# A change to a kernel

A Trainium2 kernel in raw Bass. Each change is traced through the code before it is run; then its result is given, and at the end why.

## The inputs

From the reference program:

~~~python
D_MODEL = 2048
BATCH = 1
SEQ = 256
DEPTH = 1
HEAD_DIM = 64
NSA_WIDTH = D_MODEL // 2
NSA_HEADS = NSA_WIDTH // HEAD_DIM
NSA_KV_HEADS = NSA_HEADS // 4
NSA_KV_WIDTH = NSA_KV_HEADS * HEAD_DIM
CMP_BLOCK = 32
CMP_STRIDE = 16
CMP_HIDDEN = 4 * HEAD_DIM
SEL_BLOCK = 64
SEL_TOPK = 16
WINDOW = 512
Q_BLOCK = 128
SEL_FORCE = 1.0e4
MLSTM_WIDTH = D_MODEL // 4
MLSTM_HEADS = 4
MLSTM_HEAD_DIM = MLSTM_WIDTH // MLSTM_HEADS
MLSTM_CHUNK = 64
MLSTM_CONV = 4
CONV_CHANNELS = D_MODEL // 4
CONV_WIDTH = 31
MIX_WIDTH = NSA_WIDTH + MLSTM_WIDTH + CONV_CHANNELS
IN_SPLITS = (NSA_WIDTH, NSA_KV_WIDTH, NSA_KV_WIDTH, NSA_KV_WIDTH, NSA_KV_WIDTH, NSA_KV_WIDTH, NSA_KV_WIDTH, 3 * NSA_HEADS, MLSTM_WIDTH, MLSTM_WIDTH, MLSTM_WIDTH, MLSTM_WIDTH, MLSTM_HEADS, MLSTM_HEADS, 2 * CONV_CHANNELS)
IN_WIDTH = sum(IN_SPLITS)
N_GROUPS = 4
EXPERTS_PER_GROUP = 8
N_EXPERTS = N_GROUPS * EXPERTS_PER_GROUP
EXPERT_HIDDEN = D_MODEL // 4
TOP_K_INNER = 2
MOE_BLOCK = 128
NORM_EPS = 1e-6
~~~

The reference program's inputs, by name, type and shape:

~~~text
x: float32 [1, 256, 2048]
attn_norm_g: float32 [1, 2048]
w_in: float32 [1, 2048, 5688]
cmp_pos_k: float32 [1, 32, 64]
cmp_w1_k: float32 [1, 2048, 256]
cmp_w2_k: float32 [1, 256, 64]
cmp_pos_v: float32 [1, 32, 64]
cmp_w1_v: float32 [1, 2048, 256]
cmp_w2_v: float32 [1, 256, 64]
nsa_out_g: float32 [1, 1024]
mlstm_conv_w: float32 [1, 4, 1024]
mlstm_conv_b: float32 [1, 1024]
mlstm_i_bias: float32 [1, 4]
mlstm_f_bias: float32 [1, 4]
mlstm_out_g: float32 [1, 512]
conv_w: float32 [1, 31, 512]
conv_b: float32 [1, 512]
conv_ln_g: float32 [1, 512]
conv_ln_b: float32 [1, 512]
w_out: float32 [1, 2048, 2048]
ffn_norm_g: float32 [1, 2048]
router_w_group: float32 [1, 2048, 4]
router_b_group: float32 [1, 4]
router_w_expert: float32 [1, 2048, 32]
router_b_expert: float32 [1, 4, 8]
expert_w_gate: float32 [1, 32, 2048, 512]
expert_w_up: float32 [1, 32, 2048, 512]
expert_w_down: float32 [1, 32, 512, 2048]
final_norm_g: float32 [2048]
~~~

## The kernel

This version passes the check below. Parts that the changes do not touch are left out, as marked.

~~~python
from contextlib import ExitStack
import concourse.bass as bass
import numpy as np
from concourse import mybir
F32 = mybir.dt.float32
I32 = mybir.dt.int32
ALU = mybir.AluOpType
ACT = mybir.ActivationFunctionType
AX = mybir.AxisListType.X
P = 128
T = 256
TT = T // P
D = 2048
DK = D // P
DH = 64
HEADS, GROUPS, HPG = 16, 4, 4
CMP_N, CMP_J = 15, 16
ML_H, ML_D = 4, 128
CT = 4
TAPS, ML_TAPS = 31, 4
EPS, LN_EPS = 1e-6, 1e-5
NEG = -1.0e30
E, EG, EI = 32, 4, 8
SLOTS = 64
# ... lines 25 to 66 stand in the diff
SMALL = WIDTH["gate"] + WIDTH["mi"] + WIDTH["mf"]
SLABS = ["cg0", "cg1", "ca0", "ca1", "mq0", "mq1", "mk0", "mk1", "small", "kc0", "vc0", "ks0", "kw0",
         "w1k", "w1v", "vs0", "q0", "q1", "q2", "q3", "vw0", "mv0", "mv1", "mo0", "mo1"]
def projection_units():
    units = []
    for n, name in enumerate(SLABS):
        part, s = (name, 0) if name in ("small", "w1k", "w1v") else (name[:-1], int(name[-1]))
        if part in ("small", "mv", "mo", "vs", "vw"):
            units += [(n, part, "rows", s, t) for t in range(TT)]
        elif part in ("w1k", "w1v"):
            if part == "w1v":
                units.append((n, part, "hidden", 0, 0))
        elif part == "q":
            if s % 2:
                units += [(n, part, "heads", s // 2, i) for i in range(HPG)]
        else:
            units += [(n, part, "columns", s, i) for i in range(2)]
# ... lines 84 to 105 left out
PLACED = [16 * sum(CHUNK_DMAS[h % CHUNKS] for h in range(g + 1) if SLOT_OF[h] == SLOT_OF[g]) for g in range(E * CHUNKS)]
# ... lines 107 to 127 left out
PAIRS_BY = [sum(len(b) for b in BLOCKS_OF[:s]) for s in range(len(STEPS) + 1)]
TILES_BY = [sum(2 * HPG * (t + 1) for p, t in STEPS[:s]) for s in range(len(STEPS) + 1)]
LATE_STEPS = (len(UNITS) - LATE) * DK
SLOPES = [2.0 ** (-8.0 * (h + 1) / HEADS) for h in range(HEADS)]
def build(nc, x, attn_norm_g, w_in, cmp_pos_k, cmp_w1_k, cmp_w2_k, cmp_pos_v, cmp_w1_v, cmp_w2_v, nsa_out_g,
# ... lines 133 to 135 left out
    with ExitStack() as ctx:
# ... lines 137 to 140 left out
        PS = ctx.enter_context(nc.psum_tensor("PS", [P, 8, 512], F32))
        ring = sb("ring", [P, RING, DK, 256])
        x1 = sb("x1", [P, TT, D])
        ident = sb("ident", [P, P])
        ones = sb("ones", [P, P])
        upto = sb("upto", [P, P])
        before = sb("before", [P, P])
# ... lines 148 to 151 left out
        slot_id = sb("slot_id", [P, SLOTS])
# ... lines 153 to 160 left out
        mix = mb("mix", [P, DK, T])
# ... lines 162 to 165 left out
        hT = mb("hT", [P, DK, T])
        nsa_q = mb("nsa_q", [P, 8, T])
# ... lines 168 to 202 left out
        Y2 = sb("Y2", [P, 2, D])
# ... lines 204 to 206 left out
        selw = sb("selw", [P, TT, 256])
        SW = sb("SW", [P, 2, T])
        Hs = sb("Hs", [P, 512])
        sg = sb("sg", [P, 4, SLOTS])
        hTe = sb("hTe", [P, 4, SLOTS])
        fin_g = sb("fin_g", [P, D])
# ... lines 213 to 216 left out
        wgt = sb("wgt", [P, TT, E])
        rank_p = sb("rank_p", [P, TT, NV])
        wgt_p = sb("wgt_p", [P, TT, NV])
        rw_t = sb("rw_t", [E, 2 * TT, P])
        perm = sb("perm", [E, NV])
        sort_k = sb("sort_k", [E, 3, NV])
        order_i = sb("order_i", [1, NV], I32)
        sort_c = sb("sort_c", [E, 3])
        SORT_MUL, SORT_TIE, SORT_ADD = (sort_c[:, i:i + 1] for i in range(3))
        rank_at = sb("rank_at", [E, NV])
        width_at = sb("width_at", [E, NV])
        twin_off = sb("twin_off", [P, NV])
        ovt = sb("ovt", [E, 7])
        own = sb("own", [E, 3, BLOCKS])
        blk_f = sb("blk_f", [P, 3 * BLOCKS])
        blk_i = sb("blk_i", [1, 3 * BLOCKS + 1], I32)
        blk_n = sb("blk_n", [1, 1])
# ... lines 234 to 240 stand in the diff
        small_loaded = sem("small_loaded")
        w2_loaded = sem("w2_loaded")
        bias_loaded = sem("bias_loaded")
        router_loaded = sem("router_loaded")
        gain_loaded = sem("gain_loaded")
        fing_loaded = sem("fing_loaded")
        w_loaded = [sem(f"w_loaded{s}") for s in range(RING)]
        spare_loaded = sem("spare_loaded")
        aside_loaded = sem("aside_loaded")
        e_loaded = w_loaded + [spare_loaded, aside_loaded]
        const_step = sem("const_step")
        consts_ready = sem("consts_ready")
        ssq_ready = sem("ssq_ready")
        rstd_root = sem("rstd_root")
        par_turned = sem("par_turned")
        par_saved = sem("par_saved")
        rstd_diag = sem("rstd_diag")
# ... lines 258 to 348 left out
        g_saved = sem("g_saved")
# ... lines 350 to 357 left out
        sw_saved = sem("sw_saved")
        sc_filled = sem("sc_filled")
        sc_added = sem("sc_added")
# ... lines 361 to 364 left out
        ov_act = sem("ov_act")
# ... lines 366 to 384 left out
        def halves_of(slot):
            if slot == SPARE:
                return spare_halves
            if slot == ASIDE:
                return aside_halves
# ... lines 390 to 405 left out
        for first, _ in OUT_SLOTS:
            slot_total[first] += 16 * OUT_DMAS
            out_at.append(slot_total[first])
        @block.sync
        def _(sp):
# ... lines 411 to 429 left out
            for m, pair in enumerate(OUT_SLOTS):
# ... lines 431 to 437 left out
                for half, s in enumerate(pair):
                    cols = slice(512 * m + 256 * half, 512 * m + 256 * half + 256)
                    for p in range(2):
                        for g in range(2):
                            sp.dma_start(ring[64 * g:64 * g + 64, s, 4 * p:4 * p + 4, :],
                                         wo_heads[p, g, :, :, cols]).then_inc(w_loaded[pair[0]], 16)
                    sp.dma_start(ring[:, s, 8:16, :], wo_rest[:, :, cols]).then_inc(w_loaded[pair[0]], 16)
# ... lines 445 to 451 left out
            for c in range(CHUNKS):
                sp.wait_ge(out_done, TT * [2, 2, 3, 3, 4, 4][c])
                load_chunk(E - STATIC, 0, c)
            sp.wait_ge(xn_ready, 4 * TT)
            for n in range(1, STATIC):
                for c in range(CHUNKS):
                    load_chunk(E - STATIC + n, n, c)
            sp.wait_ge(order_ready, 1)
            for n in range(STATIC, E):
# ... lines 461 to 480 left out
            for t in range(TT):
                for cols in range(2):
                    sp.wait_ge(fin_ready[2 * t + cols], 1)
                    sp.dma_start(out[0, t * P:(t + 1) * P, 1024 * cols:1024 * (cols + 1)],
                                 x1[:, t, 1024 * cols:1024 * (cols + 1)]).then_inc(stored, 16)
            sp.wait_ge(stored, 16 * 2 * TT)
        @block.gpsimd
        def _(pool):
            done = [0]
            def step(ins):
                done[0] += 1
                ins.then_inc(const_step, 1)
                pool.wait_ge(const_step, done[0])
            def triangle(tile, base, fill, col, row, op=ALU.is_ge):
                step(pool.affine_select(out=tile, in_=tile, compare_op=op, fill=fill, base=base,
                                        pattern=[[col, tile.shape[1]]], channel_multiplier=row))
            step(pool.memset(ident[:, :], 0.0))
            triangle(ident[:, :], 0, 1.0, -1, 1, ALU.not_equal)
# ... lines 499 to 523 left out
            step(pool.iota(slot_id[:, :], [[1, SLOTS]], base=0, channel_multiplier=0,
# ... lines 525 to 531 left out
            pool.iota(slot_1[:, :], [[1, SLOTS]], base=1, channel_multiplier=0,
                      allow_small_or_imprecise_dtypes=True).then_inc(slots_ready, 1)
            step(pool.memset(SORT_MUL, 32.0))
            triangle(SORT_MUL, E - STATIC - 1, 0.0, 0, -1)
            step(pool.iota(SORT_TIE, [[0, 1]], base=E, channel_multiplier=-1, allow_small_or_imprecise_dtypes=True))
            triangle(SORT_TIE, E - STATIC - 1, -1.0, 0, -1)
            step(pool.iota(SORT_ADD, [[0, 1]], base=STATIC - E, channel_multiplier=1,
                           allow_small_or_imprecise_dtypes=True))
            triangle(SORT_ADD, STATIC - E, 0.0, 0, 1)
            v = 0
            while v < NV:
                n = 1
                while v + n < NV and RANK_AT[v + n] == RANK_AT[v] + n:
                    n += 1
                step(pool.iota(rank_at[:, v:v + n], [[1, n]], base=RANK_AT[v], channel_multiplier=0,
                               allow_small_or_imprecise_dtypes=True))
                v += n
            step(pool.memset(width_at[:, :], float(SLOTS)))
            for v in range(NV):
                if WIDTH_AT[v] != SLOTS and (v == 0 or WIDTH_AT[v - 1] == SLOTS):
                    n = next((m for m in range(v, NV) if WIDTH_AT[m] == SLOTS), NV)
                    step(pool.memset(width_at[:, v:n], 32.0))
            step(pool.memset(twin_off[:, :], 0.0))
            pool.memset(twin_off[:, TWIN + 1:TWIN + 2], -float(SLOTS)).then_inc(slots_ready, 1)
        @block.tensor
        def _(pe):
# ... lines 558 to 561 left out
            def turn_input(f, t):
                for k in (2 * f, 2 * f + 1):
                    mm = pe.transpose(PS[:, 2 + f % 6, (k % 2) * T + t * P:(k % 2) * T + (t + 1) * P],
                                      x1[:, t, k * P:(k + 1) * P], ident[:, :])
# ... lines 566 to 573 left out
            pe.transpose(PS[:, 0, 0:PAR_ROWS], prow[0:PAR_ROWS, :], ident[0:PAR_ROWS, 0:PAR_ROWS])
            pe.transpose(PS[:, 1, 0:TAP_ROWS], trow[0:TAP_ROWS, :], ident[0:TAP_ROWS, 0:TAP_ROWS])\
# ... lines 576 to 578 left out
            pe.matmul(PS[:, 1, 0:T], ones[:, :], diag[:, 0, 0:T], start=True, stop=True).then_inc(rstd_spread, 1)
            for _ in range(4):
                pe.matmul(PS[:, 0, 0:T], ones[:, :], diag[:, 0, 0:T], start=True, stop=True)
# ... lines 582 to 597 left out
            def ln_mean():
                pe.wait_ge(conv_step, TAPS * CT)
                for c in range(CT):
                    mm = pe.matmul(PS[:, 5, 0:T], av_ln, cacc[:, c, :], start=(c == 0), stop=(c == CT - 1))
                mm.then_inc(ln_sum, 1)
            @piece
            def ln_square():
                pe.wait_ge(ln_cen, 1)
                for c in range(CT):
                    mm = pe.matmul(PS[:, 6, 0:T], av_ln, tmp[:, c, :], start=(c == 0), stop=(c == CT - 1))
# ... lines 608 to 615 left out
            def mlstm_scores():
# ... lines 617 to 619 left out
                for h in range(ML_H):
                    pe.matmul(PS[:, 4 + h, 0:P], mqk[:, h, 0:P], mqk[:, 4 + h, 0:P], start=True, stop=True)
                    pe.matmul(PS[:, 4 + h, P:3 * P], mqk[:, h, P:T], mqk[:, 4 + h, :], start=True, stop=True)\
                        .then_inc(qk_done, 1)
            @piece
            def mlstm_turn():
                pe.wait_ge(cmp_saved, 1)
                for h in range(ML_H):
                    pe.wait_ge(s_ready, h + 1)
                    for i in range(3):
                        mm = pe.transpose(PS[:, 4 + h, i * P:(i + 1) * P], gmb[:, h, i, :], ident[:, :])
                    mm.then_inc(s_turned, 1)
            @piece
            def mlstm_values():
                pe.wait_ge(unit_saved, units_with("mv"))
                pe.wait_ge(biased, TILES_BY[-1])
                for h in range(ML_H):
                    pe.wait_ge(sT_ready, h + 1)
                    v, b, c = slice(h * ML_D, (h + 1) * ML_D), 2 + h // 2, h % 2 * T
                    pe.matmul(PS[:, b, c:c + P], gmb[:, h, 0, :], mv[:, 0, v], start=True, stop=True)
                    pe.matmul(PS[:, b, c + P:c + T], gmb[:, h, 1, :], mv[:, 0, v], start=True, stop=False)
                    pe.matmul(PS[:, b, c + P:c + T], gmb[:, h, 2, :], mv[:, 1, v], start=False, stop=True)\
                        .then_inc(num_done, 1)
            @piece
            def mlstm_columns():
                pe.wait_ge(hm_norm, 1)
                for h in range(ML_H):
                    for t in range(TT):
                        c = h % 2 * T + t * P
                        mm = pe.transpose(PS[:, 2 + h // 2, c:c + P], mo[:, t, h * ML_D:(h + 1) * ML_D], ident[:, :])
                    mm.then_inc(hm_turned, 1)
            @piece
            def hidden_columns():
                pe.wait_ge(unit_saved, units_with("w1v"))
                pe.wait_ge(s_ready, ML_H)
                for k in range(2):
                    mm = pe.transpose(PS[:, 4, k * P:(k + 1) * P], hid[:, k * P:(k + 1) * P], ident[:, :])
# ... lines 657 to 672 left out
            def project(u):
# ... lines 674 to 685 left out
                for k in range(DK):
                    if u == 0:
                        pe.wait_ge(hT_ready, k + 1)
                    if kind == "rows":
                        cols = SMALL if part == "small" else 256
                        dst, lhs, rhs = b[:, 0:cols], hT[:, k, i * P:(i + 1) * P], w[:, k, 0:cols]
                    elif kind == "heads":
                        for g in range(2):
                            mm = pe.matmul(b[64 * g:64 * g + 64, 0:T],
# ... lines 695 to 702 left out
                    else:
                        dst, lhs, rhs = b[:, 0:T], w[:, k, i * P:(i + 1) * P], hT[:, k, :]
                    mm = pe.matmul(dst, lhs, rhs, start=(k == 0), stop=(k == DK - 1))
                mm.then_inc(unit_done, 1)
            for u in range(LATE):
                project(u)
                for piece in BETWEEN_PE.get(u, []):
# ... lines 710 to 727 left out
            def scores(s, steps):
                p, t = STEPS[s]
                for i in range(HPG):
                    for c0, c1 in ((0, 272), (272, 528))[:t + 1]:
                        if pairs[0]:
                            pe.wait_ge(biased, 2 * pairs[0])
                        for g in range(2):
                            rows = slice(64 * g, 64 * g + 64)
                            mm = pe.matmul(PS[:, 2 + g, 0:c1 - c0], nsa_q[rows, 4 * p + i, t * P:(t + 1) * P],
                                           keys[rows, p, c0:c1], start=True, stop=True)
# ... lines 738 to 740 left out
            def turned(s, j):
                br, k = BLOCKS_OF[s][j]
                for g in range(2):
# ... lines 744 to 746 left out
                    for i in range(HPG):
                        if br < 2:
                            mm = pe.transpose(PS[:, 4 + g, i * P:(i + 1) * P],
                                              sc[s % 2][:, g, i, br, k * P:(k + 1) * P], ident[:, :])
                        else:
                            mm = pe.transpose(PS[0:16, 4 + g, i * P:(i + 1) * P], sc_c[:, s % 2, g, i, :],
                                              ident[:, :])
# ... lines 754 to 779 left out
            def out_part(v, features, first, last):
# ... lines 781 to 783 left out
                for k in features:
                    if k in (0, 4):
                        pe.wait_ge(attn_out, HPG * (STEPS.index((k // 4, t)) + 1))
                    mm = pe.matmul(PS[:, v, :], mix[:, k, t * P:(t + 1) * P], ring[:, a:b + 1:b - a, k, :],
                                   start=(first and k == features[0]), stop=(last and k == features[-1]))
                if last:
                    mm.then_inc(out_done, 1)
            conv_f, ml_f, head_f = list(range(12, 16)), list(range(8, 12)), list(range(8))
# ... lines 792 to 817 left out
            def turn_chunk(m):
                pe.wait_ge(out_added, TT * (m + 1))
                for f in range(2):
# ... lines 821 to 824 left out
                    for j in (2 * f, 2 * f + 1):
                        for t in range(TT):
                            mm = pe.transpose(PS[:, 2 + f, (j % 2) * T + t * P:(j % 2) * T + (t + 1) * P],
                                              x1[:, t, 512 * m + j:512 * (m + 1):4], ident[:, :])
# ... lines 829 to 864 left out
            def sort_turn():
                pe.wait_ge(wgt_ready, 1)
                for j, table in enumerate((rank, wgt)):
                    for t in range(TT):
                        mm = pe.transpose(PS[0:E, 5, (2 * j + t) * P:(2 * j + t + 1) * P], table[:, t, :], ident[:, :])
                mm.then_inc(sort_turned, 1)
            def sort_spreads():
                pe.wait_ge(sort_ready, 1)
                for j in range(2 * TT):
                    pe.matmul(PS[:, 4, 64 * j:64 * j + NV], rw_t[:, j, :], perm[:, :], start=True, stop=True)
                pe.matmul(PS[0:1, 4, 256:256 + NV], row_id[:, :], perm[:, :], start=True, stop=True)\
# ... lines 876 to 884 left out
            def gather(q, f):
                n = 8 * q + f
                if n >= 2:
                    pe.wait_ge(g_saved, n - 1)
                width = sum(QUADS[q])
                for k in (2 * f, 2 * f + 1):
                    for t in range(TT):
                        mm = pe.matmul(PS[:, 6 + f % 2, (k % 2) * 256:(k % 2) * 256 + width], xn[:, t, k, :],
                                       sel[:, t, 0:width], start=(t == 0), stop=(t == TT - 1))
                mm.then_inc(g_filled, 1)
            def gate_up(c, column=0, width=SLOTS, slot=None):
                w = [half.rearrange("p (j n) -> p j n", j=4)
                     for half in halves_of(CHUNK_SLOT[c] if slot is None else slot)]
                for j in range(4):
                    for u in range(2):
                        mm = pe.matmul(PS[64 * u:64 * u + width, 0, :], XG[:, 4 * c + j, column:column + width],
                                       w[u][:, j, :], start=(c == 0 and j == 0), stop=(c == 3 and j == 3))
                return mm
            def hidden_turn():
                for k in range(4):
                    mm = pe.transpose(PS[:, 1, k * P:(k + 1) * P], Hs[:, k * P:(k + 1) * P], ident[:, :])
                return mm
            def down(c, width=SLOTS, slot=None):
                slot = CHUNK_SLOT[c] if slot is None else slot
                w = (spare[:, :] if slot == SPARE else ring_flat[:, slot, :]).rearrange("p (j n) -> p j n", j=2)
                for j in range(2):
                    k = 2 * (c - 4) + j
                    for b in range(2):
                        for half in range(2):
                            mm = pe.matmul(PS[64 * half:64 * half + width, 2 + b, :], hTe[:, k, 0:width],
                                           w[:, j, half * 1024 + b * 512:half * 1024 + (b + 1) * 512],
                                           start=(k == 0), stop=(k == 3))
                return mm
            turns = [0]
            def scatter(n, blocks=(0, 1)):
                at, buf, t, cols = ADDS[n]
                if 0 in blocks:
                    pe.wait_ge(y_saved_a, filled_by(n))
                    pe.wait_ge(y_saved_d, filled_by(n))
# ... lines 924 to 932 stand in the diff
                q = STEP[s][0]
                n = ADDS_AT[s][-1] + 1 if ADDS_AT[s] else 0
# ... lines 935 to 944 stand in the diff
                g = CHUNKS * LOAD[s] + c
                pe.wait_ge(e_loaded[SLOT_OF[g]], PLACED[g] + (slot_total + [0, 0])[SLOT_OF[g]])
                return SLOT_OF[g]
            def gate_ups(s, c):
                mm = gate_up(c, column_of(s), WIDTH_AT[s], chunk_here(s, c))
                if s != TWIN:
                    mm.then_inc(w_used[c], 1)
                elif c == 3:
                    mm.then_inc(twin_gate, 1)
            def turned_hidden(s):
                n = ADDS_AT[s]
                if len(n) == 2:
                    scatter(n[0])
                elif n:
                    scatter(n[0], (0,))
                pe.wait_ge(h_saved, s + 1)
# ... lines 961 to 966 left out
                    scatter(n[0], (1,))
            def downs(s):
                pe.wait_ge(hid_ready, s + 1)
                if s:
                    pe.wait_ge(y_saved_a, s)
                    pe.wait_ge(y_saved_d, s)
                for c in range(4, 6):
                    mm = down(c, WIDTH_AT[s], chunk_here(s, c))
                    if s != TWIN:
                        mm.then_inc(w_used[c], 1)
                    elif c == 5:
                        mm.then_inc(twin_down, 1)
            def first_gate_ups(q):
                s = FIRST[q]
                if q == 0:
                    keep_warm(7, 1, 8)
# ... lines 983 to 989 stand in the diff
                    pe.wait_ge(g_saved, 8 * q + 2 * c + 2)
                    gate_ups(s, c)
                    if q == 0 and c == 0:
                        sort_turn()
                    if q == 0 and c == 1:
                        sort_spreads()
                    if q == 0 and c == 2:
                        block_lists()
                    for f in range(2 * c + 3, min(2 * c + 5, 8)):
                        gather(q, f)
                    if q == 0 and c == 1:
                        block_starts()
            def whole_step(s):
                if STEP[s][1]:
                    for c in range(4):
# ... lines 1005 to 1016 stand in the diff
                            gate_ups(s, c)
                        turned_hidden(s)
                        for c in range(4):
                            gate_ups(s + 1, c)
                        downs(s)
                        turned_hidden(s + 1)
                        downs(s + 1)
                    elif s != TWIN + 1:
                        whole_step(s)
            wanted = pe.value_load(blk_i[0:1, 3 * BLOCKS:3 * BLOCKS + 1], min_val=0, max_val=BLOCKS)
            with pe.If(wanted > 0):
                with pe.Fori(0, BLOCKS) as b:
                    with pe.If(wanted > b):
                        pe.wait_ge(ov_sel, b + 1)
                        pe.wait_ge(sc_added, NG - 4)
                        pe.wait_ge(y_saved_a, NV)
                        pe.wait_ge(y_saved_d, NV)
                        for f in range(8):
                            if f >= 2:
                                pe.wait_ge(ov_act, b * OV_ACT + (f - 1))
                            for k in (2 * f, 2 * f + 1):
                                for t in range(TT):
                                    mm = pe.matmul(PS[:, 6 + f % 2, (k % 2) * 256:(k % 2) * 256 + SLOTS],
                                                   xn[:, t, k, :], sel[:, t, 0:SLOTS],
                                                   start=(t == 0), stop=(t == TT - 1))
                            mm.then_inc(ov_pe, 1)
                        for t in range(TT):
                            if t == 0:
                                pe.wait_ge(ov_act, b * OV_ACT + 7)
                            mm = pe.transpose(PS[:, 6, t * P:(t + 1) * P], selw[:, t, 0:P], ident[:, :])
                        mm.then_inc(ov_pe, 1)
                        pe.wait_ge(ov_act, b * OV_ACT + 8)
# ... lines 1049 to 1052 left out
                        pe.wait_ge(ov_act, b * OV_ACT + 10)
# ... lines 1054 to 1060 left out
                        pe.wait_ge(ov_act, b * OV_ACT + 13)
                        for i in range(4):
                            t, cols = i // 2, i % 2
                            if i >= 2:
                                pe.wait_ge(ov_dve, b * OV_DVE + i)
                            for c in range(2):
                                mm = pe.matmul(PS[:, OV_BANK[i] + c, :], SW[0:SLOTS, OV_BUF, t * P:(t + 1) * P],
                                               Y2[0:SLOTS, OV_BUF, (2 * cols + c) * 512:(2 * cols + c + 1) * 512],
# ... lines 1069 to 1076 left out
            for n in ADDS_AT[NV]:
                scatter(n)
        @block.scalar
        def _(act):
            def load_rows(dst, src, done=par_loaded):
                act.dma_start(dst, src).then_inc(done, 16)
# ... lines 1083 to 1138 left out
            def ln_std():
                act.wait_ge(ln_sq, 1)
                act.activation(pT[:, 0, 0:T], PS[:, 6, 0:T], ACT.Sqrt, bias=LN_EPS_C).then_inc(ln_root, 1)
# ... lines 1142 to 1157 left out
            def mlstm_saves():
                act.wait_ge(den_ready, 1)
                for h in range(ML_H):
                    act.wait_ge(s_turned, h + 1)
                    act.activation(gmb[:, h, :, :], PS[:, 4 + h, 0:3 * P].rearrange("p (a b) -> p a b", a=3), ACT.Copy)\
# ... lines 1163 to 1169 left out
            def mlstm_result():
                for h in range(ML_H):
                    act.wait_ge(hm_turned, h + 1)
                    act.activation(mix[:, 8 + h, :], PS[:, 2 + h // 2, h % 2 * T:h % 2 * T + T], ACT.Copy,
                                   scale=par[:, PAR["ml_g"] + h:PAR["ml_g"] + h + 1]).then_inc(hm_out, 1)
            @piece
            def hidden_save():
                act.wait_ge(hid_turned, 1)
                act.activation(hid[:, 256:512], PS[:, 4, 0:256], ACT.Copy).then_inc(hidT_ready, 1)
            @piece
            def compressed_save():
                act.wait_ge(cmp_done, 1)
                for half in range(2):
                    src = PS[64 * half:64 * half + 64, 5, 0:60].rearrange("d (p g n) -> d p g n", p=2, g=2)
                    step(act.activation(keys[64 * half:64 * half + 64, :, 0:CMP_N], src[:, :, half, :], ACT.Copy))
                act.activation(vcs[0:CMP_N, :, :], PS[0:CMP_N, 6, 0:256].rearrange("n (g d) -> n g d", g=GROUPS),
                               ACT.Copy).then_inc(cmp_saved, 1)
            def save_unit(u):
                n, part, kind, s, i = UNITS[u]
                b = PS[:, unit_bank(u), 0:256]
                f, scale, c = ACT.Copy, 1.0, 2 * s + i
# ... lines 1191 to 1196 left out
                elif part == "small":
                    b = b[:, 0:SMALL]
                    step(act.activation(gates[:, i, 0:48], b[:, 0:48], ACT.Sigmoid, bias=ZERO_C))
                    return act.activation(gates[:, i, 48:56], b[:, 48:56], ACT.Copy)
# ... lines 1201 to 1217 left out
                if f == ACT.Copy:
                    return act.activation(dst, b, f, scale=scale)
                return act.activation(dst, b, f, bias=ZERO_C[0:b.shape[0]] if part != "w1v" else small_c[64:124, 3:4])
            for u in range(LATE):
# ... lines 1222 to 1225 left out
                for name in BETWEEN_ACT.get(u, []):
# ... lines 1227 to 1248 left out
            def turned_saves(s, j):
                br, k = BLOCKS_OF[s][j]
                n = PAIRS_BY[s] + j
                rows = P if br < 2 else 16
                for g in range(2):
# ... lines 1254 to 1256 left out
                    act.activation(pT_of[n % 2][0:rows, g, :], PS[0:rows, 4 + g, :], ACT.Copy).then_inc(pT_ready, 1)
            def head_saves(s):
                p, t = STEPS[s]
                act.wait_ge(pv_done, PAIRS_BY[s + 1])
                act.activation(mix[:, 4 * p:4 * p + 4, t * P:(t + 1) * P],
                               PS[:, 6 + s % 2, :].rearrange("d (i q) -> d i q", i=HPG), ACT.Copy).then_inc(o_saved, 1)
# ... lines 1263 to 1291 left out
            load_rows(fin_g[:, :], ffn_norm_g[0].partition_broadcast(P), gain_loaded)
            def copy_chunk(m):
                for f in range(2 * m, 2 * m + 2):
                    act.wait_ge(xn_turned, f + 1)
                    act.activation(xnT[:, 2 * f:2 * f + 2, :], PS[:, 2 + f % 2, :].rearrange("p (k n) -> p k n", k=2),
                                   ACT.Copy).then_inc(xnT_ready, 1)
            for v in range(4 * TT):
                if v == 6:
                    for done in range(3):
                        copy_chunk(done)
                m, t = OUT_ORDER[v]
                act.wait_ge(out_added, v + 1)
                if v:
                    act.wait_ge(ffn_ssq, v)
                act.activation(Hs[:, :], x1[:, t, m * 512:(m + 1) * 512], ACT.Square,
                               bias=ZERO_C, accum_out=ssq[:, t, m:m + 1]).then_inc(ffn_ssq, 1)
            act.wait_ge(ffn_summed, 1)
            act.activation(st[:, 8:10], st[:, 6:8], ACT.Sqrt, bias=EPS_C, scale=1.0 / D).then_inc(ffn_root, 1)
            copy_chunk(3)
            act.wait_ge(route_max, 1)
            act.activation(rt[:, 10, :], rt[:, 9, :], ACT.Exp, bias=ZERO_C).then_inc(route_exp, 1)
            act.activation(ro[:, 7, :, 0:EG], ro[:, 6, :, 0:EG], ACT.Exp, bias=ZERO_C).then_inc(route_exp, 1)
            def save_gather(f, width):
                act.activation(XG[:, 2 * f:2 * f + 2, 0:width],
                               PS[:, 6 + f % 2, :].rearrange("p (k n) -> p k n", k=2)[:, :, 0:width],
                               ACT.Copy).then_inc(g_saved if width > SLOTS else ov_act, 1)
            HT = PS[:, 1, :].rearrange("p (k n) -> p k n", k=4)
            def hidden(s):
                if s == TWIN:
                    act.wait_ge(twin_gate, 1)
                else:
                    act.wait_ge(w_used[3], LOAD[s] + 1)
                act.activation(Hs[:, :], PS[:, 0, :], ACT.Copy).then_inc(h_saved, 1)
            def gated(s):
                act.wait_ge(h_turned_e, s + 1)
                if s:
                    act.wait_ge(hid_ready, s)
                act.activation(sg[:, :, 0:WIDTH_AT[s]], HT[:, :, 0:WIDTH_AT[s]], ACT.Silu, bias=ZERO_C)\
                    .then_inc(silu_done, 1)
            def result(s):
                if s == TWIN:
                    act.wait_ge(twin_down, 1)
                else:
                    act.wait_ge(w_used[5], LOAD[s] + 1)
                buf, r = place_of(s)
                act.activation(Y2[r:r + WIDTH_AT[s], buf, 0:1024],
# ... lines 1338 to 1348 stand in the diff
                    for f in range(8):
                        act.wait_ge(g_filled, 8 * q + f + 1)
                        save_gather(f, sum(QUADS[q]))
                if s != TWIN + 1:
                    hidden(s)
                gated(s)
# ... lines 1355 to 1361 stand in the diff
            act.wait_ge(blocks_ready, 3)
            wanted = act.value_load(blk_i[0:1, 3 * BLOCKS:3 * BLOCKS + 1], min_val=0, max_val=BLOCKS)
            with act.If(wanted > 0):
                with act.Fori(0, BLOCKS) as b:
                    with act.If(wanted > b):
                        for f in range(8):
                            act.wait_ge(ov_pe, b * OV_PE + (f + 1))
                            save_gather(f, SLOTS)
                        act.wait_ge(ov_pe, b * OV_PE + 9)
                        act.activation(SW[0:64, OV_BUF, :], PS[0:64, 6, 0:T], ACT.Copy).then_inc(ov_act, 1)
                        act.wait_ge(ov_pe, b * OV_PE + 10)
                        act.activation(Hs[:, :], PS[:, 0, :], ACT.Copy).then_inc(ov_act, 1)
                        act.wait_ge(ov_pe, b * OV_PE + 11)
                        act.activation(sg[:, :, :], HT[:, :, 0:SLOTS], ACT.Silu, bias=ZERO_C).then_inc(ov_act, 1)
                        act.wait_ge(ov_pe, b * OV_PE + 12)
                        for half in range(2):
                            act.activation(Y2[0:64, OV_BUF, 1024 * half:1024 * (half + 1)],
                                           PS[64 * half:64 * half + 64, 2:4, :].rearrange("p a b -> p (a b)"),
                                           ACT.Copy).then_inc(ov_act, 1)
                        act.wait_ge(ov_end, b + 1)
                        act.sem_inc(ov_left, 1)
                    with act.Else():
                        act.sem_inc(ov_act, OV_ACT)
            step(act.activation(st[:, 12:13], EPS_C, ACT.Sqrt, bias=ZERO_C))
            square = XG[:, :, :].rearrange("p k n -> p (k n)")
            for n in range(4):
                t, cols = n // 2, n % 2
                act.wait_ge(sc_added, NG - 3 + n)
                act.activation(square[:, 1024 * n:1024 * (n + 1)], x1[:, t, 1024 * cols:1024 * (cols + 1)], ACT.Square,
                               bias=ZERO_C, accum_out=ssq[:, t, cols:cols + 1]).then_inc(fin_ssq, 1)
                if cols == 1:
# ... lines 1393 to 1396 left out
        def _(dve):
# ... lines 1398 to 1402 left out
            def col(name, i):
# ... lines 1404 to 1406 left out
            dve.tensor_tensor(diag[:, 0, 0:T].rearrange("p (t n) -> p t n", t=TT),
                              ident[:, :].unsqueeze(1).broadcast_to([P, TT, P]),
# ... lines 1409 to 1412 left out
            rstd_b = pT[:, 0, 0:T]
            dve.wait_ge(rstd_spread, 1)
            step(dve.tensor_copy(rstd_b, PS[:, 1, 0:T]))
            dve.wait_ge(par_saved, 2)
            for k in range(DK):
                dve.wait_ge(h_turned, k // 2 + 1)
                dve.scalar_tensor_tensor(out=hT[:, k, :], in0=PS[:, 2 + (k // 2) % 6, (k % 2) * T:(k % 2 + 1) * T],
                                         scalar=col("attn_g", k), in1=rstd_b, op0=ALU.mult, op1=ALU.mult)\
# ... lines 1421 to 1424 left out
            for j in range(TAPS):
                for c in range(CT):
                    src, w = cin[:, c, j:j + T], taps[:, j * CT + c:j * CT + c + 1]
                    if j == 0:
                        ins = dve.tensor_scalar(cacc[:, c, :], src, w, col("conv_b", c), ALU.mult, ALU.add)
# ... lines 1430 to 1434 left out
            def key_taps(first, last):
                for j in range(first, last):
                    for c in range(8):
                        src = m_in[:, c, j:j + T]
                        w = col("mconv_w", 8 * j + c)
                        if j == 0:
                            ins = dve.tensor_scalar(mqk[:, c, :], src, w, col("mconv_b", c), ALU.mult, ALU.add)
# ... lines 1442 to 1461 left out
            step(dve.tensor_tensor(cacc, cacc, PS[:, 5, 0:T].unsqueeze(1).broadcast_to([P, CT, T]), ALU.subtract))
            dve.tensor_tensor(tmp, cacc, cacc, ALU.mult).then_inc(ln_cen, 1)
            dve.wait_ge(ln_root, 1)
            step(dve.reciprocal(pT[:, 0, 0:T], pT[:, 0, 0:T]))
            dve.tensor_tensor(cacc, cacc, pT[:, 0:1, 0:T].broadcast_to([P, CT, T]), ALU.mult).then_inc(ln_done, 1)
# ... lines 1467 to 1470 left out
            for t in range(TT):
                ins = dve.tensor_tensor(diag[:, t, :].rearrange("p (h s) -> p h s", h=ML_H),
                                        ident[:, :].unsqueeze(1).broadcast_to([P, ML_H, P]),
# ... lines 1474 to 1480 left out
            for b in range(2):
                for g in range(GROUPS):
                    for half in range(2):
                        r = 64 * (g % 2)
                        base = kcv[r:r + 64, 2 * b + g // 2, :]
                        src = bass.AP(base.tensor, base.offset + half, [list(base.ap[0]), [2, CMP_J], [16, CMP_N]])
# ... lines 1487 to 1574 left out
            def head_norm(s):
# ... lines 1576 to 1579 left out
                for i in range(HPG):
                    o = mix[:, 4 * p + i, t * P:(t + 1) * P]
                    dve.scalar_tensor_tensor(out=o, in0=o, scalar=col("nsa_g", 4 * p + i), in1=r[:, i * P:(i + 1) * P],
                                             op0=ALU.mult, op1=ALU.mult).then_inc(attn_out, 1)
            def mlstm_heads():
                dve.wait_ge(mo_gated, 1)
                dve.wait_ge(den_ready, 1)
                for h in range(ML_H):
                    dve.wait_ge(num_done, h + 1)
                    for t in range(TT):
                        c = h % 2 * T + t * P
# ... lines 1591 to 1625 left out
            for v in range(4 * TT):
# ... lines 1627 to 1635 left out
                dve.tensor_tensor(xn[:, t, 4 * m:4 * m + 4, :].rearrange("t j p -> t p j"),
                                  y.rearrange("t (p j) -> t p j", j=4),
                                  fin_g[:, m * 512:(m + 1) * 512].rearrange("t (p j) -> t p j", j=4), ALU.mult)\
# ... lines 1639 to 1679 left out
            def add_scattered(n):
                at, buf, t, cols = ADDS[n]
                dve.wait_ge(sc_filled, n + 1)
                y = x1[:, t, cols * 1024:(cols + 1) * 1024]
                dve.tensor_tensor(y, PS[:, 4 + 2 * cols:6 + 2 * cols, :].rearrange("p a b -> p (a b)"), y,
                                  ALU.add).then_inc(sc_added, 1)
            def runs(q):
                s, left = FIRST[q], len(QUADS[q])
                while left:
# ... lines 1689 to 1691 left out
                    yield (s if q else E - STATIC), column_of(s), n, WIDTH_AT[s]
                    s, left = s + n, left - n
            def select(q):
                table = rank_p if q else rank
                for t in range(TT):
                    for v, col, n, w in runs(q):
                        ins = dve.tensor_tensor(
                            sel[:, t, col:col + n * w].rearrange("p (a b) -> p a b", a=n),
# ... lines 1700 to 1702 left out
            def weigh(q):
                table = wgt_p if q else wgt
                dve.wait_ge(sel_ready, TT * (q + 1))
                for t in range(TT):
                    for v, col, n, w in runs(q):
                        ins = dve.tensor_tensor(
                            selw[:, t, col:col + n * w].rearrange("p (a b) -> p a b", a=n),
                            sel[:, t, col:col + n * w].rearrange("p (a b) -> p a b", a=n),
# ... lines 1711 to 1719 left out
            n_tok, more, first, end, key, place, cap = (ovt[:, i:i + 1] for i in range(7))
# ... lines 1721 to 1723 left out
            dyn = E - STATIC
# ... lines 1725 to 1735 left out
            for r in (1, 2):
                listed(dve.scalar_tensor_tensor(out=more, in0=n_tok, scalar=float(r * SLOTS), in1=more,
# ... lines 1738 to 1754 left out
            dve.tensor_copy(order_i[:, :], PS[0:1, 4, 256:256 + NV]).then_inc(order_ready, 1)
            step(dve.tensor_tensor(rank_p[:, :, :], spread_t[:, 0, :, 0:NV],
                                   twin_off[:, :].unsqueeze(1).broadcast_to([P, TT, NV]), ALU.add))
            step(dve.tensor_copy(wgt_p[:, :, :], spread_t[:, 1, :, 0:NV]))
            dve.wait_ge(blocks_pe, 1)
            number = slot_id[0:E, 0:BLOCKS]
            listed(dve.tensor_copy(first, PS[0:E, 5, 0:1]))
            listed(dve.tensor_tensor(end, first, more, ALU.add))
            listed(dve.tensor_scalar(own[:, 0, :], number, first, None, ALU.is_ge))
            listed(dve.scalar_tensor_tensor(out=own[:, 2, :], in0=number, scalar=end, in1=own[:, 0, :],
                                            op0=ALU.is_lt, op1=ALU.mult))
            listed(dve.tensor_scalar(own[:, 1, :], number, first, float(SLOTS), ALU.subtract, ALU.mult))
# ... lines 1767 to 1770 left out
            lists = PS[:, 5, 64:64 + 3 * BLOCKS]
            dve.tensor_copy(blk_f[:, :], lists).then_inc(blocks_ready, 1)
            dve.tensor_copy(blk_i[:, 0:3 * BLOCKS], lists[0:1, :]).then_inc(blocks_ready, 1)
            step(dve.tensor_reduce(blk_n[:, :], lists[0:1, 2 * BLOCKS:3 * BLOCKS], AX, ALU.add))
            dve.tensor_copy(blk_i[:, 3 * BLOCKS:3 * BLOCKS + 1], blk_n[:, :]).then_inc(blocks_ready, 1)
            for s in range(NV):
                q, i = STEP[s]
                w, (buf, r) = WIDTH_AT[s], place_of(s)
                if len(ADDS_AT[s]) == 2:
                    add_scattered(ADDS_AT[s][0])
                dve.wait_ge(silu_done, s + 1)
                dve.tensor_tensor(hTe[:, :, 0:w], HT[:, :, SLOTS:SLOTS + w], sg[:, :, 0:w], ALU.mult).then_inc(hid_ready, 1)
                if ADDS_AT[s]:
                    add_scattered(ADDS_AT[s][-1])
                if s == TWIN:
                    dve.wait_ge(twin_down, 1)
                else:
# ... lines 1788 to 1794 stand in the diff
            dve.wait_ge(blocks_ready, 3)
            wanted = dve.value_load(blk_i[0:1, 3 * BLOCKS:3 * BLOCKS + 1], min_val=0, max_val=BLOCKS)
            with dve.If(wanted > 0):
                with dve.Fori(0, BLOCKS) as b:
                    with dve.If(wanted > b):
                        e = dve.value_load(blk_i[0:1, bass.ds(b, 1)], min_val=0, max_val=E - 1)
                        for t in range(TT):
                            dve.scalar_tensor_tensor(out=sel[:, t, 0:SLOTS], in0=slot_id[:, :],
                                                     scalar=blk_f[:, bass.ds(b + BLOCKS, 1)],
                                                     in1=rank[:, t, bass.ds(e, 1)].broadcast_to([P, SLOTS]),
                                                     op0=ALU.add, op1=ALU.is_equal).then_inc(ov_step, 1)
                        dve.wait_ge(ov_step, b * TT + TT)
                        for t in range(TT):
                            ins = dve.tensor_tensor(selw[:, t, 0:SLOTS], sel[:, t, 0:SLOTS],
                                                    wgt[:, t, bass.ds(e, 1)].broadcast_to([P, SLOTS]), ALU.mult)
                        ins.then_inc(ov_sel, 1)
                        dve.wait_ge(ov_act, b * OV_ACT + 11)
                        dve.tensor_tensor(hTe[:, :, :], HT[:, :, SLOTS:2 * SLOTS], sg[:, :, :], ALU.mult)\
# ... lines 1813 to 1831 left out
            def final(t, cols):
                dve.wait_ge(fin_rstd, t + 1)
                y = x1[:, t, 1024 * cols:1024 * (cols + 1)]
                dve.scalar_tensor_tensor(out=y, in0=y, scalar=st[:, 14 + t:15 + t],
                                         in1=fin_g[:, 1024 * cols:1024 * (cols + 1)], op0=ALU.mult, op1=ALU.mult)\
                    .then_inc(fin_ready[2 * t + cols], 1)
# ... lines 1838 to 1853 left out
_OUTS = [((1, T, D), 'float32')]
# ... lines 1855 to 1872 left out
~~~

## The check

Each version is built for the chip and then run in the instruction-level simulator with its race detector on. The run must end, and the outputs must be finite and agree with the reference within bounds. A version can fail by a data race, a semaphore race, a deadlock, NaN or inf, wrong values, a read of memory that it has not written, or a refusal by the build. The simulator fills memory that was never written with NaN and refuses most reads of bytes that still belong to an earlier tile. The race detector takes semaphore waits and drains, with what follows from them, as order. Queue order serves between TensorE's matmuls and transposes, except in the row-tile case below; on another engine it does not order a compute instruction's write after an earlier compute instruction's read, whatever the distance. It also counts as data races, when nothing orders them, two engines on one PSUM bank and 32-partition quadrant, reads included; two matmuls from different row tiles of one tiling mode into one bank and quadrant; and two Pool instructions in which different Q7 cores both read or both write the same 16 partitions, the cores being counted from each operand's start partition. A wait on an engine's compute instruction covers its earlier compute instructions. Most reads of SBUF or PSUM bytes last written under another tensor's name are refused, padding included.

## Change 1, to the kernel above

~~~diff
--- before.py
+++ after.py
@@ -25,42 +25,57 @@
 RING = 6
 CHUNKS = 6
 BLOCKS = 9
-QUADS = [[64] * 4, [64, 64, 64, 32, 32], [64] * 4] + [[32] * 4] * 5
-WIDE = 3
-TWIN = 11
-STATIC = 4
+QUADS = [[64] * 2, [64, 64, 64, 32, 32], [64] * 4] + [[32] * 4] * 5 + [[32] * 2]
+OWN = {0: 1, 3: 0, 4: 1, 5: 0, 6: 1, 7: 0, 8: 1}
+TWIN = 9
+STATIC = 2
+RANK_AT = [E - STATIC + v for v in range(STATIC)] + [3, 4, 5, 6, 7, 1, 2, 0, 0] + list(range(8, E - STATIC))
 STEP = [(q, i) for q, quad in enumerate(QUADS) for i in range(len(quad))]
 NV = len(STEP)
 FIRST = [STEP.index((q, 0)) for q in range(len(QUADS))]
-RANK_AT = [E - STATIC + v for v in range(STATIC)] + [3, 4, 5, 6, 7, 1, 2, 0, 0] + list(range(8, E - STATIC))
 WIDTH_AT = [width for quad in QUADS for width in quad]
 LOAD = [v - (v > TWIN) for v in range(NV)]
+def parts_of(q):
+    columns = sum(QUADS[q])
+    if columns > P:
+        return [(0, P, 0), (P, P, 1)]
+    return [(0, columns, OWN[q])]
 def column_of(s):
     q, i = STEP[s]
     return sum(QUADS[q][:i])
 def place_of(s):
-    q = STEP[s][0]
-    return (column_of(s) // P, column_of(s) % P) if q < WIDE else ((q - WIDE) % 2, column_of(s))
+    col = column_of(s)
+    return next((buf, col - first) for first, rows, buf in parts_of(STEP[s][0]) if first <= col < first + rows)
 def scatters_at(s):
     q, i = STEP[s]
-    if q >= WIDE:
-        return [((q - WIDE + 1) % 2, i // 2, i % 2)]
-    if i == 4 or (q == 0 and i < 2):
+    if q == 0 and (len(parts_of(0)) == 1 or i < 2):
+        return []
+    if len(parts_of(q)) == 1:
+        each = 4 // len(QUADS[q])
+        return [(1 - OWN[q], n // 2, n % 2) for n in range(each * i, each * i + each)]
+    if i == 4:
         return []
     return [((i // 2 + 1) % 2, i % 2, cols) for cols in range(2)]
+def turn_at(q):
+    return 0 if q == 0 and len(QUADS[q]) == 2 else 1
+def select_at(q):
+    return 0 if q == 0 and len(QUADS[q]) == 2 else 2
 ADDS = [(s, *g) for s in range(NV) for g in scatters_at(s)]
-ADDS += [(NV, (len(QUADS) - 1 - WIDE) % 2, t, cols) for t in range(TT) for cols in range(2)]
+ADDS += [(NV, OWN[len(QUADS) - 1], t, cols) for t in range(TT) for cols in range(2)]
 ADDS_AT = [[n for n, g in enumerate(ADDS) if g[0] == s] for s in range(NV + 1)]
 NG = len(ADDS)
 def filled_by(n):
     return max(s for s in range(ADDS[n][0]) if place_of(s)[0] == ADDS[n][1]) + 1
+def rows_by(n):
+    s = filled_by(n) - 1
+    return next(rows for first, rows, buf in parts_of(STEP[s][0]) if buf == ADDS[n][1])
 def added_by(n, cols):
     return max([m for m in range(n) if ADDS[m][3] == cols], default=-1) + 1
 PAR_DMAS = 14
 ROUTER_DMAS = 11
 OV_PE, OV_ACT, OV_DVE = 16, 13, 5
 OV_BANK = [4, 2, 4, 2]
-OV_BUF = 1
+OV_BUF = 1 - OWN[len(QUADS) - 1]
 WIDTH = dict(q=1024, kc=256, vc=256, ks=256, vs=256, kw=256, vw=256, gate=48, mq=512, mk=512, mv=512, mo=512,
              mi=4, mf=4, ca=512, cg=512)
 COL = dict(zip(WIDTH, np.cumsum([0] + list(WIDTH.values()))[:-1].tolist()))
@@ -234,7 +249,7 @@
         slot_1 = sb("slot_1", [P, SLOTS])
         spare = sb("spare", [P, DK * 256])
         spare_halves = [spare[:, 0:2048], spare[:, 2048:4096]]
-        aside_halves = [Y2[:, 1, :], fin_g[:, :]]
+        aside_halves = [Y2[:, 1 - OWN.get(0, 0), :], fin_g[:, :]]
         xnT = XG
         x_loaded = [sem(f"x_loaded{t}") for t in range(TT)]
         par_loaded = sem("par_loaded")
@@ -924,9 +939,11 @@
                     pe.wait_ge(sw_saved, turns[0])
                     if added_by(n, cols):
                         pe.wait_ge(sc_added, added_by(n, cols))
+                rows = rows_by(n)
                 for b in blocks:
-                    mm = pe.matmul(PS[:, 4 + 2 * cols + b, :], SW[:, buf, t * P:(t + 1) * P],
-                                   Y2[:, buf, (2 * cols + b) * 512:(2 * cols + b + 1) * 512], start=True, stop=True)
+                    mm = pe.matmul(PS[:, 4 + 2 * cols + b, :], SW[0:rows, buf, t * P:(t + 1) * P],
+                                   Y2[0:rows, buf, (2 * cols + b) * 512:(2 * cols + b + 1) * 512],
+                                   start=True, stop=True)
                 if 1 in blocks:
                     mm.then_inc(sc_filled, 1)
             def turn_weights(s):
@@ -935,10 +952,10 @@
                 pe.wait_ge(selw_ready, q + 1)
                 if added_by(n, 1):
                     pe.wait_ge(sc_added, added_by(n, 1))
-                for col in range(0, sum(QUADS[q]), P):
+                for col, rows, buf in parts_of(q):
                     for t in range(TT):
-                        mm = pe.transpose(PS[:, 6, 2 * col + t * P:2 * col + (t + 1) * P], selw[:, t, col:col + P],
-                                          ident[:, :])
+                        mm = pe.transpose(PS[0:rows, 6, buf * T + t * P:buf * T + (t + 1) * P],
+                                          selw[:, t, col:col + rows], ident[:, :])
                 mm.then_inc(sw_filled, 1)
                 turns[0] += 1
             def chunk_here(s, c):
@@ -983,7 +1000,8 @@
                 pe.wait_ge(sel_ready, TT * (q + 1))
                 if q:
                     pe.wait_ge(sw_saved, q)
-                    pe.wait_ge(sc_added, added_by(ADDS_AT[s - 1][-1] + 1 if ADDS_AT[s - 1] else ADDS_AT[s][0], 1))
+                    if added_by(ADDS_AT[s][0], 1):
+                        pe.wait_ge(sc_added, added_by(ADDS_AT[s][0], 1))
                 for f in range(3):
                     gather(q, f)
                 for c in range(4):
@@ -1005,12 +1023,12 @@
                         gate_ups(s, c)
                 turned_hidden(s)
                 downs(s)
-                if STEP[s][1] == 1:
+                if STEP[s][1] == turn_at(STEP[s][0]):
                     turn_weights(s)
             for q in range(len(QUADS)):
                 first_gate_ups(q)
                 for s in range(FIRST[q], FIRST[q] + len(QUADS[q])):
-                    if s == FIRST[0] + 2:
+                    if ADDS_AT[s] and ADDS_AT[s][0] == 0:
                         pe.wait_ge(blocks_ready, 3)
                     if s == TWIN:
                         for c in range(4):
@@ -1338,11 +1356,13 @@
                                PS[0:WIDTH_AT[s], 2:4, :].rearrange("p a b -> p (a b)"), ACT.Copy).then_inc(y_saved_a, 1)
             def weights(q):
                 act.wait_ge(sw_filled, q + 1)
-                if q < WIDE:
+                if len(parts_of(q)) == 2:
                     act.activation(SW[:, :, :], PS[:, 6, :].rearrange("p (a b) -> p a b", a=2), ACT.Copy)\
                         .then_inc(sw_saved, 1)
                 else:
-                    act.activation(SW[:, (q - WIDE) % 2, :], PS[:, 6, 0:T], ACT.Copy).then_inc(sw_saved, 1)
+                    col, rows, buf = parts_of(q)[0]
+                    act.activation(SW[0:rows, buf, :], PS[0:rows, 6, buf * T:buf * T + T], ACT.Copy)\
+                        .then_inc(sw_saved, 1)
             for s in range(NV):
                 q, i = STEP[s]
                 if i == 0:
@@ -1355,7 +1375,7 @@
                 if s == TWIN:
                     hidden(s + 1)
                 result(s)
-                if i == 1:
+                if i == turn_at(q):
                     weights(q)
                 if s == FIRST[1]:
                     load_rows(fin_g[:, :], final_norm_g.partition_broadcast(P), fing_loaded)
@@ -1788,7 +1808,7 @@
                     dve.wait_ge(w_used[5], LOAD[s] + 1)
                 dve.tensor_copy(Y2[r:r + w, buf, 1024:2048],
                                 PS[64:64 + w, 2:4, :].rearrange("p a b -> p (a b)")).then_inc(y_saved_d, 1)
-                if i == 2 and q + 1 < len(QUADS):
+                if i == select_at(q) and q + 1 < len(QUADS):
                     dve.wait_ge(sw_filled, q + 1)
                     select(q + 1)
                     weigh(q + 1)
~~~

### Trace

1. The hunks in order.
- Constants: `QUADS` becomes `[64]*2`, the five-wide quad, `[64]*4`, five `[32]*4` and `[32]*2`. `STATIC` is 2, `TWIN` is 9, and `OWN` gives each one-part quad a buffer.
- `parts_of`, `place_of`, `scatters_at`, `rows_by` and `OV_BUF` change indices into `SW`, `Y2` and PSUM bank 6; `turn_at` and `select_at` give the step in the quad of the turn and of the select.
- `aside_halves` moves to `Y2[:, 0, :]`.
- `scatter`: K becomes `rows`, banks 4 to 7.
- `turn_weights`: transposes go to `PS[0:rows, 6, buf*T...]`.
- `first_gate_ups`: the `sc_added` wait is recomputed.
- `whole_step` and the step loop: new place of the turn and of the `blocks_ready` wait.
- ScalarE `weights`: copies rows and buffer by part; it is called at `turn_at(q)`.
- VectorE: `select(q + 1)` runs at `select_at(q)`.

2. Tables. NV = 2+5+4+20+2 = 33. `FIRST` is 0, 2, 7, 11, 15, 19, 23, 27, 31. `RANK_AT` has 2+9+22 = 33 entries, and entries 9 and 10 are both rank 0, so `TWIN = 9` is the first of the pair (q=2, i=2). Ranks 8 to 29 have width 32. Counts agree.

3. Parts. Quad 0 has 128 columns, so one part `(0, 128, 1)`. Quads 1 and 2 have 256, so two parts. Quads 3 to 7 have 128, with buffers 0,1,0,1,0. Quad 8 has 64 columns: `(0, 64, 1)`. Adds: none in q0, 8 in q1, 8 in q2, 20 in q3 to q7, 4 in q8 and 4 at the end, so NG = 44, and `NG - 4` is 40, exactly the adds before the final four.

4. Does q1 overwrite q0's results before they are scattered? Steps 0 and 1 write `Y2` buffer 1. Steps 2 and 3 scatter buffer 1 and write buffer 0. Step 4 is the first to write buffer 1 again. Its `result` waits on `w_used[5]`, which follows those scatters on the TensorE queue. `SW` for q1 is written after `sw_filled` 2, and that comes from `turn_weights(3)`, issued after the scatters of steps 2 and 3. No overlap.

5. Early turn in q0. `turn_at(0)` = 0, so after `downs(0)` bank 6 columns 256:512 are filled. The gathers' reads of bank 6 were finished by `pe.wait_ge(g_saved, 8)` at c=3. ScalarE copies `PS[0:128, 6, 256:512]` into `SW` buffer 1, and VectorE waits `sw_filled` 1 before `select(1)` and `weigh(1)`. `first_gate_ups(1)` waits `sel_ready` 4 and `sw_saved` 1. Each has a producer earlier in its own queue, so no cycle.

6. `first_gate_ups` waits. q=1: first add is 0, `added_by` gives 0, and no add has touched bank 6. q=2: first add 8, wait 8. q=3: first add 16, wait 16. All produced by VectorE in earlier steps. `blocks_ready` 3 is awaited at s=2, before add 0 writes banks 4 and 5. Closed.

7. ASIDE. `aside_halves` is read only as gate and up weights. `Y2[:, 0, :]` is first overwritten by step 2's result, which waits for `w_used[5]` to reach 3, and `fin_g` is reloaded after that same result. The load index that uses ASIDE, and any earlier user of `Y2` buffer 0, stand in left-out lines and are not judged.

8. Quad 8 operands. Transpose: input `selw[:, t, 0:64]`, output `PS[0:64, 6, 256:384]` and `384:512`, legal shapes. `SW[0:64, 1, :]` is written from 64 partitions. Steps 31 and 32 write `Y2` rows 0:32 and 32:64 of buffer 1. `rows_by` is 64 for adds 40 to 43, so only written rows are read. For steps 31 and 32 the adds are (buffer 0, t 0, cols 0/1) and (buffer 0, t 1, cols 0/1), the same two-add form as q1.

9. Quad 8 gathers. Which semaphore do the saves raise? At s=31, i=0, ScalarE runs `save_gather(f, sum(QUADS[q]))` with `sum([32, 32])` = 64. The unchanged body ends with `.then_inc(g_saved if width > SLOTS else ov_act, 1)`. `SLOTS` is 64 and `64 > 64` is false, so all eight saves would raise `ov_act`, not `g_saved`. Every earlier quad has width 128 or 256 and does raise `g_saved`; eight quads times eight saves leave it at 64.

10. TensorE side. `first_gate_ups(8)` runs `for f in range(3): gather(q, f)`, and `gather` waits `pe.wait_ge(g_saved, n - 1)` with n = 64 + f.
- f=0: needs 63, held at 64, passes.
- f=1: needs 64, passes.
- f=2: n = 66, needs 65.
Could another printed instruction raise `g_saved` to 65? The printed increment is only this one, through `save_gather`, and after q7 ScalarE calls it with 64 only. The value stays at 64.

11. Following the stall. ScalarE saves f=0 and f=1 after `g_filled` 65 and 66, raising `ov_act` to 2, then waits `g_filled` 67 for f=2. That increment belongs to `gather(8, 2)`, which TensorE never issues. VectorE at s=31 waits for `silu_done` 32 or an add of step 31, both behind TensorE. The cycle is closed, and independent of schedule and of input data: quad 8 is always executed.

12. The overflow path, briefly. `turn_weights(32)` now follows the last `downs(32)`. The final `w_used[5]` increment precedes its transposes of `selw`. VectorE's overflow branch would rewrite `selw` with no wait on `sw_filled` 9, and TensorE's overflow gathers would write bank 6 with no wait on `sw_saved` 9. Both are possible races only if `wanted > 0`, and they lie beyond quad 8, which is never passed. The `ov_act` increments would also offset the overflow waits, again later.

13. Weighing. The re-indexing of buffers, adds and rows holds through quads 0 to 7. The fault met first is certain: a 64-column quad makes `save_gather` count on `ov_act`, and `gather(8, 2)` waits for `g_saved` 65 for ever. The overflow races are conditional and later. What remains open is only the unseen load schedule. The run is expected to stop in quad 8 as a deadlock.

Verdict before the run: it deadlocks (chance of passing: 3 in 100).

### Result

The version deadlocked.

~~~text
DeadlockException: Deadlock detected!
simulate(): machine quiescent with 36 timeline(s) still parked — deadlock:
  core 0 I-5912: parked on SemWait { wait: SyncWait { sync_type: semaphore, id: 215, ant_name: Some("g_saved"), wait_mode: sem_ge_imm, wait_value: Some(65), wait_reg: None }, receive_overhead_ns: 29 }
  core 0 I-7112: parked on SemWait { wait: SyncWait { sync_type: semaphore, id: 214, ant_name: Some("g_filled"), wait_mode: sem_ge_imm, wait_value: Some(67), wait_reg: None }, receive_overhead_ns: 8 }
[cut]
~~~

## Trying a fix

Steps 9 to 11 found it: I-5912 is `gather(8, 2)` waiting for `g_saved` 65, and I-7112 is ScalarE waiting for `g_filled` 67. The final `[32] * 2` quad exposes the width test; callers must name their semaphore. Step 12's overflow hazards also need their missing waits.

~~~diff
--- before.py
+++ after.py
@@ -1048,4 +1048,5 @@
                         pe.wait_ge(ov_sel, b + 1)
                         pe.wait_ge(sc_added, NG - 4)
+                        pe.wait_ge(sw_saved, len(QUADS))
                         pe.wait_ge(y_saved_a, NV)
                         pe.wait_ge(y_saved_d, NV)
@@ -1330,8 +1331,8 @@
             act.activation(rt[:, 10, :], rt[:, 9, :], ACT.Exp, bias=ZERO_C).then_inc(route_exp, 1)
             act.activation(ro[:, 7, :, 0:EG], ro[:, 6, :, 0:EG], ACT.Exp, bias=ZERO_C).then_inc(route_exp, 1)
-            def save_gather(f, width):
+            def save_gather(f, width, saved=g_saved):
                 act.activation(XG[:, 2 * f:2 * f + 2, 0:width],
                                PS[:, 6 + f % 2, :].rearrange("p (k n) -> p k n", k=2)[:, :, 0:width],
-                               ACT.Copy).then_inc(g_saved if width > SLOTS else ov_act, 1)
+                               ACT.Copy).then_inc(saved, 1)
             HT = PS[:, 1, :].rearrange("p (k n) -> p k n", k=4)
             def hidden(s):
@@ -1387,5 +1388,5 @@
                         for f in range(8):
                             act.wait_ge(ov_pe, b * OV_PE + (f + 1))
-                            save_gather(f, SLOTS)
+                            save_gather(f, SLOTS, ov_act)
                         act.wait_ge(ov_pe, b * OV_PE + 9)
                         act.activation(SW[0:64, OV_BUF, :], PS[0:64, 6, 0:T], ACT.Copy).then_inc(ov_act, 1)
@@ -1814,4 +1815,5 @@
                     weigh(q + 1)
             dve.wait_ge(blocks_ready, 3)
+            dve.wait_ge(sw_filled, len(QUADS))
             wanted = dve.value_load(blk_i[0:1, 3 * BLOCKS:3 * BLOCKS + 1], min_val=0, max_val=BLOCKS)
             with dve.If(wanted > 0):
~~~

Quad 8 now raises `g_saved` from 64 to 72, while each overflow block keeps its `ov_act` counts. The new waits for nine turns protect `selw` and bank 6; both producers precede the overflow branches in their queues, so no cycle appears. No memory is added. The remaining risk is a race or wrong value from the left-out load schedule, the ASIDE reload or the tail, hidden by the deadlock. A pass is likely. Chance of passing: 80 in 100.

The patched version passed the check.

The pass confirms that quad 8 completes and that the added `sw_filled` wait does not deadlock. It shows no run on a chip, and it does not test the two waits alone or show that `wanted > 0` occurred. The patch cures the deadlock. The `sw_filled` wait stands outside the overflow branch, so VectorE also waits when `wanted` is 0; the final scatters already follow that turn on TensorE. All of the change is kept.

## Why change 1 failed

The rule is that a wait needs a reachable producer: the semaphore must be chosen by the path, not by a width that two paths can share. It comes from the code and the message. Before the change, the narrowest quad had 128 columns, so width told the main path from overflow. The Trainium skill's page "Debugging Trainium Hangs" lists unsatisfiable semaphore waits as a cause of hangs, so a chip would hang too.

The overflow hazards have another rule: a write after another engine's read needs a wait that covers the read. Before the change, the last turn came at i = 1 of a four-step quad. At i = 2 and 3, TensorE's scatters waited for that turn's `sw_saved`, and VectorE's adds waited for `sc_filled` raised after its transposes. With `[32] * 2` the turn follows the last step and these waits no longer cover it. The code shows this; no run does.

The trace in hindsight. The trace's verdict was right. Steps 9 to 11 decided it, and their numbers recount correctly. Step 7 left the load schedule open because its lines are left out; the passing run reports no fault in it on the simulated path.

Step 12 named a second hazard: after `turn_weights` at step 32, the printed overflow branch had no wait on `sw_filled` 9 or `sw_saved` 9. `y_saved_a` 33 comes from `result(32)`, before `weights(8)`. The patched version waits for both. The races need `wanted > 0`, no run reported them, and part of the overflow code is left out, so the pass does not prove these waits necessary.

To carry over. When a change adds a narrower group to a table, evaluate every unchanged conditional that uses the width to choose a semaphore, at the new value and at equality, and recount the waits on the semaphore it stops raising. When it also shortens the last group, check which later waits used to cover that group's reads before the next path reuses the buffers.
